# A change to a kernel

A Trainium2 kernel in raw Bass. Each change is traced through the code before it is run; then its result is given, and at the end why.

## The inputs

From the reference program:

~~~python
D_MODEL = 1024
BATCH = 1
SEQ = 1024
DEPTH = 1
DEC_BATCH = 8
DEC_SEQ = 4
PAST_LEN = 4096
PAGE_SIZE = 128
MIX_WIDTH = D_MODEL
N_ATT_HEADS = 4
ATT_HEAD_DIM = MIX_WIDTH // (4 * N_ATT_HEADS)
ATT_V_DIM = 2 * ATT_HEAD_DIM
ATT_WIDTH = N_ATT_HEADS * ATT_V_DIM
QK_WIDTH = N_ATT_HEADS * 2 * ATT_HEAD_DIM
CONV_WIDTH = MIX_WIDTH - ATT_WIDTH
CONV_K = 3
PROJ_WIDTH = 2 * QK_WIDTH + ATT_WIDTH + 3 * CONV_WIDTH
NUM_BUCKETS = 32
MAX_DISTANCE = 128
PEER_HEADS = 8
PEER_N_KEYS = 128
PEER_N_EXPERTS = PEER_N_KEYS * PEER_N_KEYS
PEER_TOPK = 16
PEER_KEY_DIM = 256
PEER_HALF = PEER_KEY_DIM // 2
PEER_BLOCK = 128
QUERY_BLOCK = 128
LN_EPS = 1e-5
DEEPNORM_ALPHA = (2.0 * DEPTH) ** 0.25
DEEPNORM_BETA = (8.0 * DEPTH) ** -0.25
kernel_name = "hybrid_diffattn_shortconv_peer_decode_step"
~~~

The reference program's inputs, by name, type and shape:

~~~text
x_prompt: float32 [1, 1024, 1024]
x_sample: float32 [8, 4, 1024]
cache_k: float32 [1, 320, 128, 4, 2, 64]
cache_v: float32 [1, 320, 128, 4, 128]
state_conv: float32 [1, 8, 2, 512]
page_table: int32 [8, 32]
c_prompt: float32 [1, 1024]
c_sample: float32 [8, 1024]
rel_bias: float32 [32, 4]
w_ada: float32 [1, 1024, 6144]
b_ada: float32 [1, 6144]
w_in: float32 [1, 1024, 3072]
lambda_q1: float32 [1, 64]
lambda_k1: float32 [1, 64]
lambda_q2: float32 [1, 64]
lambda_k2: float32 [1, 64]
subln_w: float32 [1, 128]
conv_w: float32 [1, 3, 512]
w_out: float32 [1, 1024, 1024]
ln1_g: float32 [1, 1024]
ln1_b: float32 [1, 1024]
w_pq: float32 [1, 1024, 2048]
sub_keys: float32 [1, 8, 2, 128, 128]
peer_u: float32 [1, 16384, 1024]
peer_v: float32 [1, 16384, 1024]
ln2_g: float32 [1, 1024]
ln2_b: float32 [1, 1024]
~~~

## The kernel

This version passes the check below. Parts that the changes do not touch are left out, as marked.

~~~python
import math
from contextlib import ExitStack
import numpy as np
import concourse.bass as bass
from concourse import mybir
F32 = mybir.dt.float32
U32 = mybir.dt.uint32
I32 = mybir.dt.int32
ALU = mybir.AluOpType
ACT = mybir.ActivationFunctionType
AX = mybir.AxisListType.X
ds = bass.ds
P = 128
D = 1024
KD = D // P
SEQ = 1024
TILES = SEQ // P
NB, NT = 8, 4
NS = NB * NT
NC = 1 + NB
H, DH, DV = 4, 64, 128
AW = H * DV
PAGES = 32
POOL = 320
# ... lines 25 to 34 left out
BANK = 512
# ... lines 36 to 41 left out
def take(eng, sem, n=1):
    eng.wait_ge(sem, n)
    eng.sem_inc(sem, -n)
class Steps:
    def __init__(self, eng, sem):
        self.eng, self.sem, self.n = eng, sem, 0
# ... lines 48 to 50 left out
    def done(self):
        self.eng.wait_ge(self.sem, self.n)
    def reset(self):
        if self.n:
            self.done()
            self.eng.sem_inc(self.sem, -self.n)
            self.n = 0
    def tell(self, *sems):
        self.done()
        for s in sems:
            self.eng.sem_inc(s, 1)
def flat(ap):
    return ap.rearrange("p a n -> p (a n)")
def over(ap, n):
    return ap.unsqueeze(2).to_broadcast([ap.shape[0], ap.shape[1], n])
def build(nc, A):
    with ExitStack() as top:
# ... lines 68 to 75 left out
        def sbuf(stack, name, shape, dt=F32):
            return stack.enter_context(nc.sbuf_tensor("sb_" + name, shape, dt))
        psum = top.enter_context(nc.psum_tensor("psum", [P, 8, BANK], F32))
# ... lines 79 to 82 left out
        ident = sbuf(top, "ident", [P, P])
# ... lines 84 to 89 left out
        with ExitStack() as mid:
# ... lines 91 to 93 left out
            o_att = sbuf(mid, "o_att", [P, TILES + 1, AW])
            o_convT = sbuf(mid, "o_convT", [P, H, SEQ + NS])
# ... lines 96 to 108 left out
def condition(nc, A, sem, sbuf, psum, mod_dram, ident, sel, ones, modT, lam, eps, **_):
    NBLK, SL = 12, 3
    with ExitStack() as st:
# ... lines 112 to 126 left out
        with nc.Block() as block:
            @block.sync
            def _(sp):
                sp.dma_start(c[0:1, :], A["c_prompt"]).then_inc(consts, 16)
                sp.dma_start(c[1:NC, :], A["c_sample"]).then_inc(consts, 16)
                sp.dma_start(ident[:], A["const_ident"]).then_inc(consts, 16)
# ... lines 133 to 135 left out
                with sp.Fori(0, NBLK // SL) as i:
                    for u in range(SL):
                        take(sp, w_free[u])
                        sp.dma_start(w[:, u], w_v[:, :, ds((i * SL + u) * BANK, BANK)]).then_inc(w_land[u], 16)
                        sp.dma_start(b[:, u, :], A["b_ada"][:, ds((i * SL + u) * BANK, BANK)]).then_inc(w_land[u], 16)
# ... lines 141 to 144 left out
            def _(act):
# ... lines 146 to 148 left out
                nc.scalar.copy(cT[:], psum[:, 2, 0:KD * NC].rearrange("p (k c) -> p k c", k=KD)).then_inc(cT_sbuf, 1)
                with act.Fori(0, NBLK // 6) as i:
                    for n in range(6):
                        take(act, m_psum[n % 2])
                        act.sem_inc(w_free[n % SL], 1)
                        nc.scalar.copy(mod[:, ds((i * 6 + n) * BANK, BANK)], psum[0:NC, n % 2, :]).then_inc(m_free[n % 2], 1)
# ... lines 155 to 212 left out
def project(nc, A, sem, sbuf, psum, ident, modT, qT, kT, v, o_convT, **_):
    with ExitStack() as outer, ExitStack() as st:
# ... lines 215 to 233 left out
        def tiles(eng, body):
            with eng.Fori(0, TILES // 2) as i:
                for u in range(2):
                    body(u, i * 2 + u)
            body(0, None)
        with nc.Block() as block:
            @block.sync
            def _(sp):
                sp.dma_start(w[:, :, 0:2 * AW], w_v[:, :, 0:2 * AW]).then_inc(S["w_land"], 16)
                sp.dma_start(w[:, :, 2 * AW:3 * AW], w_v[:, :, 2 * AW:3 * AW]).then_inc(S["w_land"], 16)
                def body(u, t):
                    take(sp, D2["x_free"][u])
                    if t is None:
                        sp.dma_start(x[0:NS, u, :], xs).then_inc(D2["x_land"][u], 16)
                    else:
                        sp.dma_start(x[:, u, :], flat(x_t[:, ds(t, 1), :])).then_inc(D2["x_land"][u], 16)
# ... lines 250 to 255 left out
                def body(u, t):
                    n = NS if t is None else P
                    take(pe, D2["x_land"][u], 16)
                    take(pe, D2["xT_free"][0])
                    for k in range(KD):
                        ins = nc.tensor.transpose(psum[:, k // 4, (k % 4) * P:(k % 4) * P + n],
                                                  x[0:n, u, k * P:(k + 1) * P], ident[0:n, 0:n])
                    ins.then_inc(D2["xT_ready"][0], 1)
                    take(pe, D2["hT_ready"][u])
                    for j in range(3):
                        take(pe, D2["proj_free"][0])
                        for k in range(KD):
                            ins = nc.tensor.matmul(psum[0:n, 2 + j, :], hTt[:, u, k, 0:n], w[:, k, j * AW:(j + 1) * AW],
                                                   start=(k == 0), stop=(k == KD - 1))
                        ins.then_inc(D2["proj_ready"][0], 1)
                    take(pe, D2["qk_ready"][u])
                    take(pe, D2["qkT_free"][0])
                    for j in range(2 * H):
                        ins = nc.tensor.transpose(psum[:, 5 + j // 4, (j % 4) * P:(j % 4) * P + n],
                                                  qk[0:n, u, j * P:(j + 1) * P], ident[0:n, 0:n])
                    ins.then_inc(D2["qkT_psum"][0], 1)
                tiles(pe, body)
            @block.scalar
            def _(act):
# ... lines 280 to 282 left out
                def body(u, t):
                    n = NS if t is None else P
                    at = SEQ if t is None else t * P
                    for j in range(3):
                        take(act, D2["proj_ready"][0])
                        if j == 0:
                            take(act, D2["stored"][u], 32)
                        if j < 2:
                            step(nc.scalar.copy(qk[0:n, u, j * AW:(j + 1) * AW], psum[0:n, 2 + j, :]))
                        else:
                            step(nc.scalar.copy(vo[0:n, u, :], psum[0:n, 2 + j, :]))
                        step.tell(D2["proj_free"][0])
                        if j == 1:
                            act.sem_inc(D2["qk_ready"][u], 1)
                    if t is None:
                        act.dma_start(ks_out, qk[0:NS, u, AW:2 * AW]).then_inc(D2["stored"][u], 16)
                        act.dma_start(vs_out, vo[0:NS, u, :]).then_inc(D2["stored"][u], 16)
                        step(nc.scalar.copy(v[0:NS, TILES, :], vo[0:NS, u, :]))
                    else:
                        act.dma_start(flat(k_out[:, ds(t, 1), :]), qk[:, u, AW:2 * AW]).then_inc(D2["stored"][u], 16)
                        act.dma_start(flat(v_out[:, ds(t, 1), :]), vo[:, u, :]).then_inc(D2["stored"][u], 16)
                        step(nc.scalar.copy(flat(v[:, ds(t, 1), :]), vo[:, u, :]))
                    take(act, D2["qkT_psum"][0])
                    src = psum[:, 5:7, :].rearrange("p b (h n) -> p b h n", h=H)
                    step(nc.scalar.mul(qT[:, :, ds(at, n)], src[:, 0, :, 0:n], DH ** -0.5))
                    step(nc.scalar.copy(kT[:, :, ds(at, n)], src[:, 1, :, 0:n]))
                    step.tell(D2["qkT_free"][0])
                    step.reset()
# ... lines 311 to 319 left out
                def body(u, t):
                    take(dve, D2["xT_ready"][0])
                    if t is not None:
                        for k in range(KD):
                            src = psum[:, k // 4, (k % 4) * P:(k % 4 + 1) * P]
                            step(nc.vector.tensor_scalar(hTt[:, u, k, :], src, modT[:, 1, k, 0:1], modT[:, 0, k, 0:1],
                                                         ALU.mult, ALU.add))
                        step.tell(D2["hT_ready"][u], D2["xT_free"][0], D2["x_free"][u])
                        step(nc.vector.tensor_copy(hT[:, :, ds(t * P, P)], hTt[:, u]))
                    else:
                        for k in range(KD):
                            src = psum[:, k // 4, (k % 4) * P:(k % 4) * P + NS].rearrange("p (b t) -> p b t", t=NT)
                            dst = hTt[:, u, k, 0:NS].rearrange("p (b t) -> p b t", t=NT)
                            step(nc.vector.tensor_tensor(dst, src, over(modT[:, 1, k, 1:NC], NT), ALU.mult))
                        step.done()
                        for k in range(KD):
                            dst = hTt[:, u, k, 0:NS].rearrange("p (b t) -> p b t", t=NT)
                            step(nc.vector.tensor_tensor(dst, dst, over(modT[:, 0, k, 1:NC], NT), ALU.add))
                        step.tell(D2["hT_ready"][u], D2["xT_free"][0])
                        step(nc.vector.tensor_copy(hT[:, :, SEQ:SEQ + NS], hTt[:, u, :, 0:NS]))
                    step.reset()
                tiles(dve, body)
        st.close()
        conv(nc, A, sem, sbuf, psum, hT, o_convT)
def conv(nc, A, sem, sbuf, psum, hT, o_convT):
    with ExitStack() as st:
# ... lines 346 to 364 left out
        with nc.Block() as block:
            @block.sync
            def _(sp):
# ... lines 368 to 373 left out
                with sp.Fori(0, H) as c:
                    for j in range(3):
                        take(sp, free[j])
                        sp.dma_start(w[:, j], w_v[:, :, ds(c * P + COL[j], P)]).then_inc(land[j], 16)
# ... lines 378 to 400 left out
            def _(act):
                with act.Fori(0, H) as c:
                    for part, (at, n) in enumerate(PARTS):
# ... lines 404 to 408 left out
                        nc.scalar.copy(gc[:, at:at + n], where(part, 0)).then_inc(gc_ready, 1)
            @block.vector
            def _(dve):
# ... lines 412 to 417 left out
                with dve.Fori(0, H) as c:
# ... lines 419 to 444 left out
                    step(nc.vector.tensor_copy(zslast[:, ds(c, 1)].rearrange("p a b r -> p (a b) r"), zs[:, :, NT:NT + 2]))
                    step.reset()
                dve.sem_inc(last_ready, 1)
def prompt_attention(nc, A, sem, sbuf, psum, toep_dram, ident, ones, lam, qT, kT, v, o_att, **_):
    with ExitStack() as st:
# ... lines 450 to 452 left out
        bias = sbuf(st, "bias_now", [P, H, SEQ])
        e = sbuf(st, "scores", [P, 2, 2, SEQ])
        wgt = sbuf(st, "weights", [P, SEQ])
        wT = sbuf(st, "weightsT", [P, TILES, P])
        mx, nmx = sbuf(st, "row_max", [P, 2, 2]), sbuf(st, "neg_max", [P, 2, 2])
        z, rz = sbuf(st, "row_sum", [P, 2, 2]), sbuf(st, "row_scale", [P, 2])
        names = ("staged_pe staged_dve stage_free s_ready s_free e_ready p_ready w_ready w_free wT_psum wT_free wT_ready "
                 "o_ready o_free").split()
        T = {n: sem("at_" + n) for n in names}
        dve_c, act_c, pool_c = sem("at_dve"), sem("at_act"), sem("at_pool")
        def tiles(eng, body):
            for nb in (1, 2):
                with eng.Fori(0, TILES // 2) as i:
                    body(i + (nb - 1) * (TILES // 2), nb)
        with nc.Block() as block:
            @block.gpsimd
            def _(pool):
                step = Steps(pool, pool_c)
                def body(t, nb):
                    take(pool, T["stage_free"])
                    step(nc.gpsimd.tensor_copy(q_now[:], qT[:, :, ds(t * P, P)]))
                    step(nc.gpsimd.tensor_copy(bias[:, :, 0:nb * BANK], strip[:, :, ds(SEQ - t * P, nb * BANK)]))
                    step.tell(T["staged_pe"], T["staged_dve"])
                    step.reset()
                tiles(pool, body)
            @block.tensor
            def _(pe):
# ... lines 480 to 482 left out
                pe.sem_inc(T["o_free"], 1)
                def scores(h, nb):
                    take(pe, T["s_free"])
                    for m in range(2):
                        for b in range(nb):
                            ins = nc.tensor.matmul(psum[:, 2 * m + b, :], q_now[m * DH:(m + 1) * DH, h, :],
                                                   kT[m * DH:(m + 1) * DH, h, b * BANK:(b + 1) * BANK], start=True, stop=True)
                    ins.then_inc(T["s_ready"], 1)
                def values(h, nb):
                    take(pe, T["w_ready"])
                    take(pe, T["wT_free"])
                    for j in range(4 * nb):
                        ins = nc.tensor.transpose(psum[:, 4 + j // 4, (j % 4) * P:(j % 4 + 1) * P],
                                                  wgt[:, j * P:(j + 1) * P], ident[:])
                    ins.then_inc(T["wT_psum"], 1)
                    take(pe, T["wT_ready"])
                    if h == 0:
                        take(pe, T["o_free"])
                    for j in range(4 * nb):
                        ins = nc.tensor.matmul(psum[:, 6, h * DV:(h + 1) * DV], wT[:, j, :], v[:, j, h * DV:(h + 1) * DV],
# ... lines 503 to 505 left out
                def body(t, nb):
                    take(pe, T["staged_pe"])
                    scores(0, nb)
                    for h in range(H):
                        if h + 1 < H:
                            scores(h + 1, nb)
                        values(h, nb)
                tiles(pe, body)
            @block.vector
            def _(dve):
                step = Steps(dve, dve_c)
                dve.sem_inc(T["stage_free"], 1)
                def biased(h, nb):
                    take(dve, T["s_ready"])
                    u = h % 2
                    for m in range(2):
                        step(nc.vector.tensor_tensor_reduce(
                            e[:, u, m, 0:nb * BANK], flat(psum[:, 2 * m:2 * m + nb, :]), bias[:, h, 0:nb * BANK], 1.0, MASKED,
                            ALU.add, ALU.max, mx[:, u, m:m + 1]))
                    step.done()
                    step(nc.vector.tensor_scalar(nmx[:, u, :], mx[:, u, :], -1.0, None, ALU.mult))
# ... lines 527 to 529 left out
                def combined(h, nb):
# ... lines 531 to 534 left out
                    step(nc.vector.tensor_tensor(rz[:, 1:2], rz[:, 1:2], lam[:, 1:2], ALU.mult))
                    step.done()
                    step(nc.vector.tensor_scalar(e[:, u, 1, 0:nb * BANK], e[:, u, 1, 0:nb * BANK], rz[:, 1:2], None, ALU.mult))
                    step.done()
                    take(dve, T["w_free"])
                    step(nc.vector.scalar_tensor_tensor(out=wgt[:, 0:nb * BANK], in0=e[:, u, 0, 0:nb * BANK], scalar=rz[:, 0:1],
                                                        in1=e[:, u, 1, 0:nb * BANK], op0=ALU.mult, op1=ALU.add))
                    step.tell(T["w_ready"])
                def body(t, nb):
                    take(dve, T["staged_dve"])
                    biased(0, nb)
                    for h in range(H):
                        if h + 1 < H:
                            biased(h + 1, nb)
                        combined(h, nb)
                    step.reset()
                tiles(dve, body)
            @block.scalar
            def _(act):
                step = Steps(act, act_c)
                def exps(h, nb):
                    take(act, T["e_ready"])
                    u = h % 2
                    for m in range(2):
                        step(nc.scalar.activation(e[:, u, m, 0:nb * BANK], e[:, u, m, 0:nb * BANK], ACT.Exp,
                                                  bias=nmx[:, u, m:m + 1], accum_out=z[:, u, m:m + 1]))
                    step.tell(T["p_ready"])
                def turned(h, nb):
                    take(act, T["wT_psum"])
                    act.sem_inc(T["w_free"], 1)
                    step(nc.scalar.copy(wT[:, 0:4 * nb, :].rearrange("p j n -> p (j n)"), flat(psum[:, 4:4 + nb, :])))
                    step.tell(T["wT_ready"], T["wT_free"])
                def body(t, nb):
                    exps(0, nb)
                    for h in range(H):
                        if h + 1 < H:
                            exps(h + 1, nb)
                        turned(h, nb)
                    take(act, T["o_ready"])
                    step(nc.scalar.copy(flat(o_att[:, ds(t, 1), :]), psum[:, 6, :]))
                    step.tell(T["o_free"])
                    step.reset()
                tiles(act, body)
def toeplitz(nc, A, sem, sbuf, psum, toep_dram, strip):
    with ExitStack() as st:
# ... lines 580 to 585 left out
        cuts = [(a, min(BANK, TOEP - a)) for a in range(0, TOEP, BANK)]
        with nc.Block() as block:
# ... lines 588 to 600 left out
            def _(pe):
                pe.wait_ge(wide, 1)
                pe.wait_ge(land, 32)
                for h in range(H):
                    if h >= 2:
                        pe.wait_ge(ev, h - 1)
                    for n, (a, w) in enumerate(cuts):
# ... lines 608 to 618 left out
            def _(act):
                for h in range(H):
                    act.wait_ge(ps, h + 1)
                    f = psum[:, 4 * (h % 2):4 * (h % 2) + 4, :].rearrange("p b n -> p (b n)")[:, 0:TOEP]
                    nc.scalar.copy(rows[:, h, :], f).then_inc(ev, 1)
def sample_attention(nc, A, sem, sbuf, psum, ident, lam, qT, kT, v, o_att, **_):
    R = H * 2 * NT
    CH = 4
    NCH = PAGES // CH
    WROW = 2 + AW + NB * R
    with ExitStack() as st:
        pt = sbuf(st, "page_table", [1, NB * PAGES], I32)
        kp = sbuf(st, "k_pages", [P, 2, CH, AW])
        vp = sbuf(st, "v_pages", [P, 2, CH, AW])
        kpT = sbuf(st, "k_pagesT", [P, 2, H, CH * P])
# ... lines 634 to 642 left out
        vb = sbuf(st, "v_new", [NT, NB, AW])
        vb_now = sbuf(st, "v_new_now", [NT, AW])
        sc = sbuf(st, "scores_s", [R, PAST + NT])
        pT = sbuf(st, "probsT", [P, PAGES + 1, R])
# ... lines 647 to 650 left out
        om = sbuf(st, "o_masked", [R, AW])
        zero = sbuf(st, "zeros_s", [R, NS + AW])
        T = {n: sem("sa_" + n) for n in
             ("tab small q_ready bias_psum setup k_free0 k_free1 k_land0 k_land1 v_free0 v_free1 v_land0 v_land1 "
              "kT_act kT_dve kT_done_act kT_done_dve kT_free_act kT_free_dve s_ready s_free s_copied q_now max_ready "
              "exp_ready z_ready pT_psum pT_ready pT_free o_psum om_ready om_free sum_ready").split()}
        dve_c, act_c = sem("sa_dve"), sem("sa_act")
        EXPS, VSLOT = NCH // 2, 3
        def exp_cols(p):
            return slice(p * 2 * BANK, (p + 1) * 2 * BANK + (NT if p == EXPS - 1 else 0))
        def samples(eng, body):
            body(0, None)
            with eng.Fori(0, NB - 1) as i:
                body(i + 1, i)
            body(None, NB - 1)
        with nc.Block() as block:
            @block.sync
            def _(sp):
                sp.dma_start(pt[:], A["page_table"].rearrange("(a b) n -> a (b n)", a=1)).then_inc(T["tab"], 16)
                sp.dma_start(rel[0:BUCKETS, :], A["rel_bias"]).then_inc(T["small"], 16)
                sp.dma_start(hot[:], A["const_tail"]).then_inc(T["small"], 16)
                sp.dma_start(rows[:], A["const_rows"]).then_inc(T["small"], 16)
                for b in range(NB):
                    sp.dma_start(vb[:, b, :], v[b * NT:(b + 1) * NT, TILES, :]).then_inc(T["small"], 16)
                sp.wait_ge(T["tab"], 16)
                cache_k = A["cache_k"][0].rearrange("g p h m d -> g p (h m d)")
                cache_v = A["cache_v"][0].rearrange("g p h d -> g p (h d)")
# ... lines 678 to 687 stand in the diff
                            load(cache_k, kp, "k", b, c)
                        if prev is not None and c >= NCH // 2:
                            for j in range(2):
                                load(cache_v, vp, "v", prev, 2 * (c - NCH // 2) + j)
                samples(sp, body)
            @block.tensor
            def _(pe):
# ... lines 695 to 709 left out
                def turn_keys(c):
                    u = c % 2
                    take(pe, T[f"k_land{u}"], 16 * CH)
                    for h in range(H):
                        who = "act" if h % 2 else "dve"
                        take(pe, T[f"kT_free_{who}"])
                        for g in range(CH):
                            ins = nc.tensor.transpose(psum[:, h, g * P:(g + 1) * P], kp[:, u, g, h * P:(h + 1) * P], ident[:])
# ... lines 718 to 726 left out
                def score_new(b):
                    take(pe, T["s_free"])
                    for h in range(H):
                        ins = nc.tensor.matmul(psum[0:R, 4, 0:NT], q_now[:, h, :], kT[:, h, ds(b * NT + SEQ, NT)],
                                               start=(h == 0), stop=(h == H - 1))
                    ins.then_inc(T["s_ready"], 1)
                def turn_probs(g):
# ... lines 734 to 736 left out
                    for j in range(8 if g < EXPS else 1):
# ... lines 738 to 740 left out
                        ins = nc.tensor.transpose(psum[0:n, 5, col:col + R], ex[:, at:at + n], ident[0:R, 0:R])
                    ins.then_inc(T["pT_psum"], 1)
                def values(c):
                    take(pe, T[f"v_land{c % 2}"], 16 * CH)
                    if c % 2 == 0:
                        take(pe, T["pT_ready"])
                    for g in range(CH):
                        ins = nc.tensor.matmul(psum[0:R, 7, :], pT[:, c * CH + g, :], vp[:, c % 2, g, :],
                                               start=(c == 0 and g == 0), stop=False)
                    ins.then_inc(T[f"v_free{c % 2}"], 1)
                def body(b, prev):
                    if b is not None:
                        take(pe, T["q_now"])
                        turn_keys(0)
                    for c in range(NCH):
                        if b is not None:
                            if c + 1 < NCH:
                                turn_keys(c + 1)
                            score(c)
                        if prev is not None:
                            if 1 <= c <= EXPS + 1:
                                turn_probs(c - 1)
                            if VSLOT <= c < VSLOT + NCH // 2:
                                values(2 * (c - VSLOT))
                                values(2 * (c - VSLOT) + 1)
                            if c == VSLOT + NCH // 2 - 1:
                                take(pe, T["pT_ready"])
                                nc.tensor.matmul(psum[0:R, 7, :], pT[0:NT, PAGES, :], vb_now[:],
                                                 start=False, stop=True).then_inc(T["o_psum"], 1)
                    if b is not None:
                        score_new(b)
                    if prev is not None:
                        take(pe, T["om_ready"])
                        nc.tensor.matmul(psum[0:NS, 6, :], comb[:], om[:], start=False, stop=False,
                                         skip_group_check=True).then_inc(T["om_free"], 1)
# ... lines 776 to 780 left out
            def _(act):
                step = Steps(act, act_c)
                act.wait_ge(T["setup"], 1)
                def copy_keys(c):
                    for h in (1, 3):
# ... lines 786 to 788 left out
                        step(nc.scalar.copy(kpT[:, c % 2, h, :], psum[:, h, :]))
                        step.tell(T["kT_done_act"], T["kT_free_act"])
                def body(b, prev):
                    if b is not None:
                        copy_keys(0)
                    for c in range(NCH):
                        if b is not None and c + 1 < NCH:
                            copy_keys(c + 1)
                        if prev is not None and c < EXPS:
                            if c == 0:
                                take(act, T["max_ready"])
                            s = exp_cols(c)
                            step(nc.scalar.activation(ex[:, s], sc[:, s], ACT.Exp, bias=nmx[:], accum_out=z[:, c:c + 1]))
                            step.tell(*([T["exp_ready"]] + ([T["z_ready"]] if c == EXPS - 1 else [])))
                        if b is not None:
                            take(act, T["s_ready"])
                            step(nc.scalar.activation(sc[:, c * BANK:(c + 1) * BANK], psum[0:R, 4, :], ACT.Identity, bias=far[:]))
                            step.tell(T["s_free"], T["s_copied"])
                    if b is not None:
                        take(act, T["s_ready"])
                        step(nc.scalar.activation(sc[:, PAST:PAST + NT], psum[0:R, 4, 0:NT], ACT.Identity, bias=far[:]))
                        step.tell(T["s_free"], T["s_copied"])
                    step.reset()
                samples(act, body)
                act.wait_ge(T["sum_ready"], 1)
                nc.scalar.copy(o_att[0:NS, TILES, :], psum[0:NS, 6, :]).then_inc(act_c, 1)
                act.wait_ge(act_c, 1)
            @block.vector
            def _(dve):
# ... lines 818 to 827 left out
                for h in range(H):
                    for m in range(2):
                        part = slice(m * DH, (m + 1) * DH)
                        r = h * 2 * NT + m * NT
                        step(nc.vector.tensor_copy(q_all[part, :, h, r:r + NT],
                                                   qT[part, h, SEQ:SEQ + NS].rearrange("p (b t) -> p b t", t=NT)))
# ... lines 834 to 838 left out
                step(nc.vector.tensor_scalar(coef[:], rows[:, 1:2], lam[0:R, 1:2], rows[:, 0:1], ALU.mult, ALU.add))
                step.tell(T["setup"], T["setup"])
                step.reset()
                mask, combs = rows[:, 2:2 + AW], rows[:, 2 + AW:].rearrange("p (b n) -> p b n", b=NB)
# ... lines 843 to 847 left out
                def body(b, prev):
                    if b is not None:
                        step(nc.vector.tensor_copy(q_now[:], q_all[:, ds(b, 1)].rearrange("p a h r -> p (a h) r")))
                        step.tell(T["q_now"])
                        copy_keys(0)
                    if prev is not None:
                        step(nc.vector.tensor_copy(vb_now[:], vb[:, ds(prev, 1), :].rearrange("p a n -> p (a n)")))
                    for c in range(NCH):
                        if b is not None and c + 1 < NCH:
                            copy_keys(c + 1)
                        if b is not None:
                            take(dve, T["s_copied"])
                            if c < NCH - 1:
                                step(nc.vector.tensor_reduce(mxs[:, c:c + 1], sc[:, c * BANK:(c + 1) * BANK], AX, ALU.max))
                        if prev is not None and 1 <= c <= EXPS + 1:
# ... lines 863 to 867 left out
                            else:
                                step(nc.vector.tensor_copy(pT[0:NT, PAGES, :], psum[0:NT, 5, 0:R]))
                            step.tell(T["pT_ready"], T["pT_free"])
                        if prev is not None and c == EXPS + 1:
                            take(dve, T["z_ready"])
                            step(nc.vector.tensor_reduce(rz[:], z[:], AX, ALU.add))
# ... lines 874 to 876 left out
                            step(nc.vector.tensor_tensor(rz[:], rz[:], coef[:], ALU.mult))
                            step.done()
                            take(dve, T["om_free"])
                            step(nc.vector.tensor_scalar(comb[:], combs[:, ds(prev, 1), :].rearrange("p a n -> p (a n)"),
                                                         rz[:], None, ALU.mult))
                    if prev is not None:
                        take(dve, T["o_psum"])
                        step(nc.vector.tensor_tensor(om[:], psum[0:R, 7, :], mask, ALU.mult))
                        step.tell(T["om_ready"])
                    if b is not None:
                        take(dve, T["s_copied"])
                        step(nc.vector.tensor_tensor(sc[:, PAST - P:], sc[:, PAST - P:], tail[:], ALU.add))
                        step.done()
                        step(nc.vector.tensor_reduce(mxs[:, NCH - 1:NCH], sc[:, (NCH - 1) * BANK:], AX, ALU.max))
# ... lines 891 to 893 left out
                        step(nc.vector.tensor_scalar(nmx[:], mx[:], -1.0, None, ALU.mult))
                        step.tell(T["max_ready"])
                    step.reset()
# ... lines 897 to 899 left out
def bcast_rows(nc, psum, bank, lhsT, row_ap):
    for n in range(2):
        ins = nc.tensor.matmul(psum[:, bank + n, :], lhsT, row_ap[:, n * BANK:(n + 1) * BANK], start=True, stop=True)
    return ins
def mix(nc, A, sem, sbuf, psum, x1_dram, h2_dram, mod_dram, gate2, ident, sel, ones, eps, o_att, o_convT, **_):
    with ExitStack() as st:
        w = sbuf(st, "w_out", [P, KD, D])
        mod = sbuf(st, "mod_rest", [NC, 4 * D])
        gate = sbuf(st, "gate1", [P, 2, D])
        sc2, sh2 = sbuf(st, "scale2", [P, 2, D]), sbuf(st, "shift2", [P, 2, D])
        lnr = sbuf(st, "ln1_rows", [1, 2, D])
        lng = sbuf(st, "ln1", [P, 2, D])
# ... lines 912 to 921 stand in the diff
        h2 = sbuf(st, "h2_out", [P, 2, D])
        bn, ag, sd = sbuf(st, "bn1", [P, 2, 6]), sbuf(st, "ag1", [P, 2]), sbuf(st, "sd1", [P, 1])
# ... lines 924 to 929 stand in the diff
        h2_t = h2_dram[0:SEQ, :].rearrange("(t p) d -> p t d", p=P)
# ... lines 931 to 941 stand in the diff
                sp.dma_start(lnr[:, 0, :], A["ln1_g"]).then_inc(T["small"], 16)
                sp.dma_start(lnr[:, 1, :], A["ln1_b"]).then_inc(T["small"], 16)
                sp.dma_start(subr[:], A["subln_w"]).then_inc(T["small"], 16)
                sp.dma_start(mod[:], mod_dram[:, GATE1 * D:]).then_inc(T["small"], 16)
                sp.dma_start(w[:], A["w_out"][0].rearrange("(k p) n -> p k n", p=P)).then_inc(T["w_land"], 16)
                def body(u, t):
                    take(sp, T[f"x_free{u}"])
                    if t is None:
# ... lines 950 to 973 stand in the diff
                for n, (lhsT, row, _) in enumerate(ROWS):
                    if n >= 2:
                        take(pe, T["rows_free"])
                    bcast_rows(nc, psum, 4 + 2 * (n % 2), lhsT, row).then_inc(T["rows_psum"], 1)
# ... lines 978 to 998 stand in the diff
                for n in range(len(ROWS) + 1):
                    take(act, T["rows_psum"])
                    if n < len(ROWS):
                        step(nc.scalar.copy(ROWS[n][2], flat(psum[:, 4 + 2 * (n % 2):6 + 2 * (n % 2), :])))
                    else:
                        step(nc.scalar.mul(sub[:], psum[:, 4, 0:DV], 1.0 - LAM_INIT))
                    step.tell(T["rows_free"])
                step.tell(T["rows_ready"])
# ... lines 1007 to 1020 stand in the diff
                    take(act, T[f"x1_ready{u}"])
                    if t is None:
                        for g in range(P // NS):
                            rows = slice(SEQ + g * NS, SEQ + (g + 1) * NS)
                            act.dma_start(x1_dram[rows, :], x1[0:NS, u, :]).then_inc(T[f"stored{u}"], 16)
                            act.dma_start(h2_dram[rows, :], h2[0:NS, u, :]).then_inc(T[f"stored{u}"], 16)
                    else:
# ... lines 1028 to 1049 stand in the diff
                    step(nc.vector.reciprocal(rt[0:n, :], rt[0:n, :]))
# ... lines 1051 to 1062 stand in the diff
                                                        op0=ALU.mult, op1=ALU.add))
                    step.tell(T[f"x_free{u}"])
                    for c in range(2):
                        step(nc.vector.bn_stats(bn[0:n, c, :], t1[0:n, c * BANK:(c + 1) * BANK]))
                    step.done()
                    step(nc.vector.bn_aggr(ag[0:n, :], bn[0:n].rearrange("p a b -> p (a b)")))
                    step.tell(T["var_ready"])
                    take(dve, T["sd_ready"])
                    step(nc.vector.reciprocal(sd[0:n, :], sd[0:n, :]))
                    step.done()
                    step(nc.vector.tensor_scalar(t1[0:n, :], t1[0:n, :], ag[0:n, 0:1], sd[0:n, :], ALU.subtract, ALU.mult))
                    step.done()
                    step(nc.vector.tensor_tensor(t1[0:n, :], t1[0:n, :], lng[0:n, 0, :], ALU.mult))
                    step.done()
                    take(dve, T[f"stored{u}"], 32)
                    step(nc.vector.tensor_tensor(x1[0:n, u, :], t1[0:n, :], lng[0:n, 1, :], ALU.add))
                    step.done()
                    s = int(t is None)
                    step(nc.vector.tensor_tensor(h2[0:n, u, :], x1[0:n, u, :], sc2[0:n, s, :], ALU.mult))
                    step.done()
# ... lines 1083 to 1089 stand in the diff
    USES = SEL // RING
    with ExitStack() as st:
        w = sbuf(st, "w_pq", [P, KD, HP * P])
        subT = sbuf(st, "sub_keysT", [P, HP, PK])
        ring = sbuf(st, "ring", [P, RING, 2 * D])
        stage = sbuf(st, "index_stage", [P, 4, GROUP], U32)
        e_all = sbuf(st, "experts", [P, TILES + 1, SEL], U32)
        g_all = sbuf(st, "gates", [P, TILES + 1, SEL])
# ... lines 1098 to 1115 left out
        T = {n: sem("pr_" + n) for n in
             ("w_land consts rows_psum rows_free rows_ready sub_psum sub_free setup_pe "
              "hsel_land hsel_free_pe hsel_free_act hsel_now hT_psum hT_ready qp_psum qp_ready qT_psum qT_ready sc_psum sc_ready sc_free "
              "e_ready staged hcur_ready hcur_free dots_ready dots_free diag_ready diag_free f_psum f_free f_ready "
              "gx_ready gx_done g_ready var_ready sd_ready y_ready y_stored xres_land xres_free w_free").split()}
# ... lines 1121 to 1127 left out
        def run(eng, expert, select, finish=lambda t, c: None, tidy=lambda: None):
# ... lines 1129 to 1139 left out
            with eng.Fori(1, TILES - 1) as t:
                beside(t, t - 1, t + 1)
            beside(TILES - 1, TILES - 2, None)
            beside(None, TILES - 1, "none")
# ... lines 1144 to 1146 left out
        def index(t):
            return TILES if t is None else t
        def groups_of(t):
            return GROUPS // COPIES if t is None else GROUPS
        with nc.Block() as block:
            @block.sync
            def _(sp):
# ... lines 1154 to 1159 left out
                def select(t, c):
                    if c == 0:
                        take(sp, T["hsel_free_pe"])
                        take(sp, T["hsel_free_act"])
                        sp.dma_start(h_sel[:], flat(h2_t[:, ds(index(t), 1), :])).then_inc(T["hsel_land"], 16)
                def store(t):
# ... lines 1166 to 1168 left out
                    else:
                        sp.dma_start(flat(y_t[:, ds(t, 1), :]), f[:]).then_inc(T["y_stored"], 16)
                def residual(t):
                    take(sp, T["xres_free"])
                    sp.dma_start(x_res[:], flat(x1_t[:, ds(index(t), 1), :])).then_inc(T["xres_land"], 16)
# ... lines 1174 to 1176 left out
                with sp.Fori(0, TILES - 2) as i:
# ... lines 1178 to 1181 left out
                store(TILES - 2)
                residual(TILES - 1)
                store(TILES - 1)
# ... lines 1185 to 1188 left out
            def _(pool):
                step = Steps(pool, pool_c)
                def expert(t, c):
# ... lines 1192 to 1195 left out
                    for s in range(GROUP):
                        take(pool, slot_free[(c * GROUP + s) % RING])
                        if s == 0:
                            src = e_all[:, ds(index(t), 1), c * GROUP:(c + 1) * GROUP]
                            step(nc.gpsimd.tensor_copy(stage[:, c % 4, :], flat(src)))
# ... lines 1201 to 1205 left out
                run(pool, expert, lambda t, c: None, tidy=step.reset)
            @block.tensor
            def _(pe):
# ... lines 1209 to 1216 left out
                for j in range(HP):
                    ins = nc.tensor.transpose(psum[:, 4 + j // 4, (j % 4) * PK:(j % 4 + 1) * PK], qT[:, j, :], ident[:])
# ... lines 1219 to 1221 left out
                def expert(t, c):
# ... lines 1223 to 1227 left out
                    for s in range(GROUP):
                        take(pe, T["diag_ready"])
                        slot = (c * GROUP + s) % RING
                        for n in range(2):
                            ins = nc.tensor.matmul(psum[:, n, :], diag[:, c % 2, s, :], ring[:, slot, D + n * BANK:D + (n + 1) * BANK],
# ... lines 1233 to 1237 left out
                def select(t, c):
                    if c == 0:
                        take(pe, T["hsel_land"], 16)
                        for k in range(KD):
                            ins = nc.tensor.transpose(psum[:, 2 + k // 4, (k % 4) * P:(k % 4 + 1) * P], h_sel[:, k * P:(k + 1) * P], ident[:])
                        ins.then_inc(T["hT_psum"], 1)
                    elif c <= 8:
# ... lines 1245 to 1247 left out
                        for k in range(4 * half, 4 * half + 4):
                            ins = nc.tensor.matmul(psum[:, 4 + n, :], hT[:, k, :], w[:, k, n * BANK:(n + 1) * BANK],
# ... lines 1250 to 1252 left out
                    elif c in (9, 10):
# ... lines 1254 to 1258 left out
                        for j in range(8):
                            hp = (c - 9) * 8 + j
                            ins = nc.tensor.transpose(psum[:, 2 + j // 4, (j % 4) * P:(j % 4 + 1) * P], sc[:, hp, :], ident[:])
# ... lines 1262 to 1270 left out
            def _(act):
                step = Steps(act, act_c)
                act.wait_ge(T["rows_psum"], 1)
                step(nc.scalar.copy(lng[:, 0], flat(psum[:, 0:2, :])))
                step(nc.scalar.copy(lng[:, 1], flat(psum[:, 2:4, :])))
                step(nc.scalar.copy(subT[:].rearrange("p j n -> p (j n)"), flat(psum[:, 4:8, :])))
                step.tell(T["rows_ready"], T["hsel_free_act"])
                step.reset()
                def expert(t, c):
# ... lines 1280 to 1282 left out
                    if c == 0:
                        take(act, T["hcur_free"])
                        take(act, T["g_ready"])
                        step(nc.scalar.copy(h_cur[:], h_sel[:]))
# ... lines 1287 to 1291 left out
                    for s in range(GROUP):
                        k = c * GROUP + s
                        step(nc.scalar.activation(wgt[:, u, s:s + 1], act_g[:, u, s:s + 1], ACT.Copy,
                                                  scale=g_all[:, ds(index(t), 1), k:k + 1].rearrange("p a b -> p (a b)")))
                    step.done()
                    take(act, T["diag_free"])
                    for s in range(GROUP):
                        nc.scalar.activation(diag[:, u, s, :], (fold if t is None else ident)[:], ACT.Copy,
                                             scale=wgt[:, u, s:s + 1]).then_inc(T["diag_ready"], 1)
                    if c == last:
# ... lines 1302 to 1304 left out
                        step(nc.scalar.copy(f[:], flat(psum[:, 0:2, :])))
                        step.tell(T["f_ready"], T["f_free"])
                def select(t, c):
                    if c == 0:
                        take(act, T["hT_psum"])
                        act.sem_inc(T["hsel_free_pe"], 1)
                        step(nc.scalar.copy(hT[:].rearrange("p k n -> p (k n)"), flat(psum[:, 2:4, :])))
                        step.tell(T["hT_ready"])
                    elif c in (2, 4, 6, 8):
# ... lines 1314 to 1317 left out
                        step(nc.scalar.copy(sc[:, 4 * n:4 * n + 4, :].rearrange("p j n -> p (j n)"), psum[:, 4 + n, :]))
# ... lines 1319 to 1506 left out
    for name, shape in _OUTS.items():
# ... lines 1508 to 1511 left out
~~~

## The check

Each version is built for the chip and then run in the instruction-level simulator with its race detector on. The run must end, and the outputs must be finite and agree with the reference within bounds. A version can fail by a data race, a semaphore race, a deadlock, NaN or inf, wrong values, a read of memory that it has not written, or a refusal by the build. The simulator fills memory that was never written with NaN and refuses most reads of bytes that still belong to an earlier tile.

## Change 1, to the kernel above

~~~diff
--- before.py
+++ after.py
@@ -678,10 +678,11 @@
                 def load(cache, slots, x, b, c):
                     u = c % 2
                     take(sp, T[f"{x}_free{u}"])
-                    with sp.Fori(0, CH) as g:
-                        page = sp.value_load(pt[0:1, ds(g + (b * PAGES + c * CH), 1)], min_val=0, max_val=POOL - 1)
-                        sp.dma_start(slots[:, u, ds(g, 1), :].rearrange("p a n -> p (a n)"),
-                                     cache[ds(page, 1)].rearrange("a p n -> (a p) n")).then_inc(T[f"{x}_land{u}"], 16)
+                    pages = [sp.value_load(pt[0:1, ds(b * PAGES + (c * CH + g), 1)], min_val=0, max_val=POOL - 1)
+                             for g in range(CH)]
+                    for g, page in enumerate(pages):
+                        sp.dma_start(slots[:, u, g, :], cache[ds(page, 1)].rearrange("a p n -> (a p) n"))\
+                            .then_inc(T[f"{x}_land{u}"], 16)
                 def body(b, prev):
                     for c in range(NCH):
                         if b is not None:
@@ -912,10 +913,10 @@
         subr = sbuf(st, "subln_row", [1, DV])
         sub = sbuf(st, "subln", [P, DV])
         x = sbuf(st, "x_res", [P, 2, D])
-        o_now = sbuf(st, "o_now", [P, AW])
-        c_now = sbuf(st, "oc_now", [P, H, P])
-        sq = sbuf(st, "o_sq", [P, AW])
-        oT = sbuf(st, "oT", [P, H, P])
+        o_now = sbuf(st, "o_now", [P, 2, AW])
+        c_now = sbuf(st, "oc_now", [P, 2, H, P])
+        sq = sbuf(st, "o_sq", [P, 2, AW])
+        oT = sbuf(st, "oT", [P, 2, H, P])
         ss, rt = sbuf(st, "ss", [P, H]), sbuf(st, "rt", [P, H])
         t1 = sbuf(st, "t1", [P, D])
         x1 = sbuf(st, "x1_out", [P, 2, D])
@@ -924,6 +925,7 @@
         T = {n: sem("mx_" + n) for n in
              ("w_land small rows_psum rows_free staged o_free x_land0 x_land1 x_free0 x_free1 ss_ready rt_ready on_ready "
               "oT_psum oT_ready mix_psum mix_free var_ready sd_ready rows_ready x1_ready0 x1_ready1 stored0 stored1").split()}
+        TURN = (0, 5)
         dve_c, act_c, pool_c = sem("mx_dve"), sem("mx_act"), sem("mx_pool")
         x_t = A["x_prompt"][0].rearrange("(t p) d -> p t d", p=P)
         x1_t = x1_dram[0:SEQ, :].rearrange("(t p) d -> p t d", p=P)
@@ -931,11 +933,18 @@
         ROWS = [(sel[:, s], mod[:, (kind - GATE1) * D:(kind - GATE1 + 1) * D], dst[:, s])
                 for kind, dst in ((GATE1, gate), (SCALE2, sc2), (SHIFT2, sh2), (GATE2, gate2)) for s in range(2)]
         ROWS += [(ones[0:1, :], lnr[:, j, :], lng[:, j]) for j in range(2)]
-        def tiles(eng, body):
-            with eng.Fori(0, TILES // 2) as i:
+        def tiles(eng, ahead, rest):
+            ahead(0, 0)
+            with eng.Fori(0, TILES // 2 - 1) as i:
                 for u in range(2):
-                    body(u, i * 2 + u)
-            body(0, None)
+                    ahead(1 - u, i * 2 + (u + 1))
+                    rest(u, i * 2 + u)
+            for t in (TILES - 2, TILES - 1):
+                ahead(1 - t % 2, t + 1 if t + 1 < TILES else None)
+                rest(t % 2, t)
+            rest(0, None)
+        def nothing(u, t):
+            pass
         with nc.Block() as block:
             @block.sync
             def _(sp):
@@ -950,24 +959,24 @@
                         sp.dma_start(x[0:NS, u, :], A["x_sample"].rearrange("b t d -> (b t) d")).then_inc(T[f"x_land{u}"], 16)
                     else:
                         sp.dma_start(x[:, u, :], flat(x_t[:, ds(t, 1), :])).then_inc(T[f"x_land{u}"], 16)
-                tiles(sp, body)
+                tiles(sp, nothing, body)
             @block.gpsimd
             def _(pool):
                 step = Steps(pool, pool_c)
                 def body(u, t):
                     take(pool, T["o_free"])
                     if t is None:
-                        step(nc.gpsimd.tensor_copy(o_now[0:NS, :], o_att[0:NS, TILES, :]))
-                        step(nc.gpsimd.tensor_copy(c_now[:, :, 0:NS], o_convT[:, :, SEQ:SEQ + NS]))
+                        step(nc.gpsimd.tensor_copy(o_now[0:NS, u, :], o_att[0:NS, TILES, :]))
+                        step(nc.gpsimd.tensor_copy(c_now[:, u, :, 0:NS], o_convT[:, :, SEQ:SEQ + NS]))
                     else:
-                        step(nc.gpsimd.tensor_copy(o_now[:], flat(o_att[:, ds(t, 1), :])))
-                        step(nc.gpsimd.tensor_copy(c_now[:], o_convT[:, :, ds(t * P, P)]))
+                        step(nc.gpsimd.tensor_copy(o_now[:, u, :], flat(o_att[:, ds(t, 1), :])))
+                        step(nc.gpsimd.tensor_copy(c_now[:, u], o_convT[:, :, ds(t * P, P)]))
                     step.tell(T["staged"])
                     step.reset()
-                tiles(pool, body)
+                tiles(pool, body, nothing)
             @block.tensor
             def _(pe):
-                pe.sem_inc(T["o_free"], 1)
+                pe.sem_inc(T["o_free"], 2)
                 pe.sem_inc(T["x_free0"], 1)
                 pe.sem_inc(T["x_free1"], 1)
                 pe.wait_ge(T["small"], 64)
@@ -978,21 +987,23 @@
                 take(pe, T["rows_free"])
                 nc.tensor.matmul(psum[:, 4, 0:DV], ones[0:1, :], subr[:], start=True, stop=True).then_inc(T["rows_psum"], 1)
                 pe.wait_ge(T["w_land"], 16)
-                def body(u, t):
+                def turn(u, t):
                     n = NS if t is None else P
                     take(pe, T["on_ready"])
                     for h in range(H):
-                        ins = nc.tensor.transpose(psum[:, 0, h * P:h * P + n], sq[0:n, h * P:(h + 1) * P], ident[0:n, 0:n])
+                        ins = nc.tensor.transpose(psum[:, TURN[u], h * P:h * P + n], sq[0:n, u, h * P:(h + 1) * P], ident[0:n, 0:n])
                     ins.then_inc(T["oT_psum"], 1)
+                def product(u, t):
+                    n = NS if t is None else P
                     take(pe, T["mix_free"])
                     take(pe, T["oT_ready"])
                     for k in range(KD):
-                        lhsT = oT[:, k, 0:n] if k < H else c_now[:, k - H, 0:n]
+                        lhsT = oT[:, u, k, 0:n] if k < H else c_now[:, u, k - H, 0:n]
                         for c in range(2):
-                            ins = nc.tensor.matmul(psum[0:n, 1 + c, :], lhsT, w[:, k, c * BANK:(c + 1) * BANK],
+                            ins = nc.tensor.matmul(psum[0:n, 1 + 2 * u + c, :], lhsT, w[:, k, c * BANK:(c + 1) * BANK],
                                                    start=(k == 0), stop=(k == KD - 1))
                     ins.then_inc(T["mix_psum"], 1)
-                tiles(pe, body)
+                tiles(pe, turn, product)
             @block.scalar
             def _(act):
                 step = Steps(act, act_c)
@@ -1007,14 +1018,17 @@
                 act.sem_inc(T["stored0"], 32)
                 act.sem_inc(T["stored1"], 32)
                 step.reset()
-                def body(u, t):
+                def ahead(u, t):
                     n = NS if t is None else P
                     take(act, T["ss_ready"])
                     step(nc.scalar.activation(rt[0:n, :], ss[0:n, :], ACT.Sqrt, bias=eps[0:n, :], scale=1.0 / DV))
                     step.tell(T["rt_ready"])
                     take(act, T["oT_psum"])
-                    step(nc.scalar.copy(oT[:, :, 0:n], psum[:, 0, :].rearrange("p (h n) -> p h n", h=H)[:, :, 0:n]))
+                    step(nc.scalar.copy(oT[:, u, :, 0:n], psum[:, TURN[u], :].rearrange("p (h n) -> p h n", h=H)[:, :, 0:n]))
                     step.tell(T["oT_ready"])
+                    step.reset()
+                def rest(u, t):
+                    n = NS if t is None else P
                     take(act, T["var_ready"])
                     step(nc.scalar.activation(sd[0:n, :], ag[0:n, 1:2], ACT.Sqrt, bias=eps[0:n, :]))
                     step.tell(T["sd_ready"])
@@ -1028,22 +1042,22 @@
                         act.dma_start(flat(x1_t[:, ds(t, 1), :]), x1[:, u, :]).then_inc(T[f"stored{u}"], 16)
                         act.dma_start(flat(h2_t[:, ds(t, 1), :]), h2[:, u, :]).then_inc(T[f"stored{u}"], 16)
                     step.reset()
-                tiles(act, body)
+                tiles(act, ahead, rest)
                 act.wait_ge(T["stored0"], 32 * (P // NS))
                 act.wait_ge(T["stored1"], 32)
             @block.vector
             def _(dve):
                 step = Steps(dve, dve_c)
-                dve.sem_inc(T["mix_free"], 1)
+                dve.sem_inc(T["mix_free"], 2)
                 dve.wait_ge(T["rows_ready"], 1)
                 step(nc.vector.tensor_scalar(sc2[:], sc2[:], 1.0, None, ALU.add))
                 step.reset()
-                def body(u, t):
+                def ahead(u, t):
                     n = NS if t is None else P
                     take(dve, T["staged"])
                     for h in range(H):
-                        o = o_now[0:n, h * DV:(h + 1) * DV]
-                        step(nc.vector.tensor_tensor_reduce(sq[0:n, h * DV:(h + 1) * DV], o, o, 1.0, 0.0, ALU.mult, ALU.add,
+                        o = o_now[0:n, u, h * DV:(h + 1) * DV]
+                        step(nc.vector.tensor_tensor_reduce(sq[0:n, u, h * DV:(h + 1) * DV], o, o, 1.0, 0.0, ALU.mult, ALU.add,
                                                             ss[0:n, h:h + 1]))
                     step.tell(T["ss_ready"])
                     take(dve, T["rt_ready"])
@@ -1051,12 +1065,15 @@
                     step.done()
                     for h in range(H):
                         s = slice(h * DV, (h + 1) * DV)
-                        step(nc.vector.scalar_tensor_tensor(out=sq[0:n, s], in0=o_now[0:n, s], scalar=rt[0:n, h:h + 1],
+                        step(nc.vector.scalar_tensor_tensor(out=sq[0:n, u, s], in0=o_now[0:n, u, s], scalar=rt[0:n, h:h + 1],
                                                             in1=sub[0:n, :], op0=ALU.mult, op1=ALU.mult))
                     step.tell(T["on_ready"])
+                    step.reset()
+                def rest(u, t):
+                    n = NS if t is None else P
                     take(dve, T["mix_psum"])
                     dve.sem_inc(T["o_free"], 1)
-                    step(nc.vector.tensor_tensor(t1[0:n, :], flat(psum[0:n, 1:3, :]), gate[0:n, int(t is None), :], ALU.mult))
+                    step(nc.vector.tensor_tensor(t1[0:n, :], flat(psum[0:n, 1 + 2 * u:3 + 2 * u, :]), gate[0:n, int(t is None), :], ALU.mult))
                     step.tell(T["mix_free"])
                     take(dve, T[f"x_land{u}"], 16)
                     step(nc.vector.scalar_tensor_tensor(out=t1[0:n, :], in0=x[0:n, u, :], scalar=ALPHA, in1=t1[0:n, :],
@@ -1083,7 +1100,7 @@
                     step(nc.vector.tensor_tensor(h2[0:n, u, :], h2[0:n, u, :], sh2[0:n, s, :], ALU.add))
                     step.tell(T[f"x1_ready{u}"])
                     step.reset()
-                tiles(dve, body)
+                tiles(dve, ahead, rest)
 def peer(nc, A, sem, sbuf, psum, x1_dram, h2_dram, ident, ones, eps, gate2, **_):
     GROUPS = SEL // GROUP
     COPIES = P // NS
~~~

### Trace

1. The hunks in order.
- `load` in `sample_attention`: the `Fori` over four pages becomes four `value_load`s and then four DMAs into `slots[:, u, g, :]`. Semaphores `{x}_free{u}` and `{x}_land{u}`.
- `o_now`, `c_now`, `sq` and `oT` gain a dimension of 2.
- `TURN = (0, 5)` names the PSUM banks for the transposes.
- `tiles(eng, ahead, rest)` runs `ahead` one tile before `rest`.
- SP: `body` becomes `rest`. Pool: `body` becomes `ahead`, with slot `u`.
- PE: `o_free` starts at 2, `body` splits into `turn` and `product`, and the product goes to banks `1 + 2u` and `2 + 2u`.
- ACT: splits into `ahead` (rt, oT) and `rest` (sd, stores), with an added reset.
- DVE: `mix_free` starts at 2, and it splits into `ahead` (squares, norm) and `rest`.

2. Page loads. The index was `g + (b * PAGES + c * CH)` and is now `b * PAGES + (c * CH + g)`. For b=0, c=0 it gives 0..3; for b=7, c=7 it gives 252..255, inside the 256 columns of `pt`. `pt` is covered by `sp.wait_ge(T["tab"], 16)`. Each DMA moves [128, 512] on both sides. Four completions of 16 add 64, which `take(pe, T[f"k_land{u}"], 16 * CH)` takes whole, so no partial count is trusted. The slot is guarded by `take(sp, T[f"{x}_free{u}"])` ahead of all four.

3. Could four live page values per call be too many? Statically there are 8 calls in the first body, 16 in the loop and 8 in the last, so 128 `value_load`s stand in the program instead of 32 inside loops. Each value is dead after its DMA. No printed line gives a register limit, and the Trainium skill does not say; it remains a residual build risk, not a finding.

4. The tile schedule. `ahead(0, 0)` comes first. The loop runs i = 0..2: at i=0 it runs ahead(1,1), rest(0,0), ahead(0,2), rest(1,1); at i=2 it runs ahead(1,5), rest(0,4), ahead(0,6), rest(1,5). Then t=6 gives ahead(1,7), rest(0,6); t=7 gives ahead(0,None), rest(1,7); the end is rest(0,None). Each of nine tiles gets one `ahead` and one `rest` with the same u. `t = 0` passes as an integer and is not None. SP keeps its old tile order with `nothing`.

5. Pool staging. `o_free` starts at 2, so tiles 0 and 1 are staged without help. Could tile 2 overwrite slot 0 early? The third take needs the DVE's `dve.sem_inc(T["o_free"], 1)`, which follows `take(dve, T["mix_psum"])` of tile 0. By then PE has read `c_now[:, 0]`, and DVE has closed its reads of `o_now[:, 0]` through `step.tell(T["on_ready"])`. DVE also took `staged` for tile 1 before that increment, so both initial tokens are spent and only the DVE increment can meet the third wait. For the last tile, slot 0 is freed by rest(0,6).

6. `staged` can reach 2 before DVE takes it. Both increments come from Pool in order after its copies are done, so the first wait is always met by the first one.

7. `sq` and the transposes. DVE writes `sq[:, 0]` again in ahead(0,2). That follows rest(0,0), whose `mix_psum` comes from product(0), behind turn(0) on PE; MATMULs complete in program order there, so the read is over. PE overwrites bank 0 in turn(2) only after product(0), which took `oT_ready` of tile 0, told after the ACT copy was done. Bank 5 has the same argument with product(1) before turn(3).

8. Could `oT_ready` mislead product(0)? ACT may have told tiles 0 and 1, giving 2; the increments are in ACT order and tile 0 is the earlier, so the take of 1 covers slot 0. `oT[:, 0]` is rewritten by ACT ahead(0,2), after ACT rest(0,0), whose `var_ready` stands behind DVE's take of `mix_psum`. That closes the read by product(0).

9. Product banks. u=0 uses banks 1 and 2, u=1 uses 3 and 4, and transposes use 0 and 5: all disjoint. `mix_free` starts at 2; product(2) takes the third token, which needs rest(0,0) to finish reading banks 1 and 2 (`step.tell(T["mix_free"])`). product(1) would wait on turn(2), hence on DVE ahead(2) after rest(0), so `mix_psum` never exceeds 1. Each bank holds one accumulation group opened by `start=(k == 0)`, so `has_written` bits cleared there (the Trainium skill's PSUM page) belong to no other open group.

10. The setup rows use banks 4 to 7, which now overlap TURN[1]=5 and the product's bank 4. Does anything keep turn(1) or product(1) off them? ACT tells `rows_ready` after all row copies, including `sub` from bank 4. DVE runs `dve.wait_ge(T["rows_ready"], 1)` before any `on_ready`, and PE's turn takes `on_ready`. The chain ACT to DVE to PE orders every row read before the first mix write. Closed.

11. Single buffers `ss` and `rt`. DVE writes `ss` for tile t+1 after taking `rt_ready` of t, told when ACT's read was done. ACT writes `rt` for t+1 after `ss_ready` of t+1, which follows the DVE's completed reads at `on_ready` of t. `ag`, `sd`, `bn` and `t1` are used only in `rest`, in the old order; rest(t+1) rewrites `ag` after DVE took `sd_ready` of t.

12. Deadlock. Starting up: Pool stages 0 and 1; DVE ahead(0) to ACT `rt_ready` to DVE `on_ready` to PE turn(0) to ACT oT; then the same for tile 1; PE product(0) to DVE rest(0) to ACT rest(0) to DVE to the stores. Every engine orders ahead(t+1) before rest(t), so each waits only on something earlier in the common order. At the end ahead(None) needs `o_free` from rest(6), already past.

13. `Steps` counts. Both halves end in `step.reset()` on ACT and DVE, so `n` is 0 at each loop edge. The split functions each define `n` where used. The final `stored0` is still 128 = 32 * 4 from tile None, with tile 6's 32 taken by rest(0,None).

14. Space. The four doubled buffers add 8 KiB per partition. Printed mix buffers come to about 133 KiB, with `o_att` and `o_convT` 34.5 KiB, about 168 KiB before a few long-lived tensors; the usable size is about 208 KiB. Not near the limit.

15. Weighing. The riskiest new access is bank 5 and bank 4 reuse after the setup rows, closed by `dve.wait_ge(T["rows_ready"], 1)` ahead of `on_ready`. Next is slot reuse of `c_now`, closed by `o_free` after `mix_psum`. The unresolved point is only how the build handles many page values. The forecast is a pass.

Verdict before the run: it passes the check (chance of passing: 80 in 100).

### Result

The version passed the check.

## Why change 1 passed

A near version failed with a data race:

~~~text
RaceCondition: Single-core race (core 0)
WRITE(sb_o_sq) without proper synchronization with prior op READ(sb_o_sq) which is PE instruction #3152, but this WRITE is only synchronized with PE instructions through #3151.
Prior Instruction I-6080 :  PE Matmult out=[dt.float32@psum_set:[[4096, 128], [1, 128]]] in=[dt.float32@sb_ident_set:[[128, 128], [1, 128]], dt.float32@sb_o_sq_set:[[512, 128], [1, 128]]] start_tensor_calc=True stop_tensor_calc=True is_transpose=True tile_size=(128, 128) tile_position=(0, 0) 
[cut]
~~~

From that version to this one:

~~~diff
--- before.py
+++ after.py
@@ -916,5 +916,5 @@
         o_now = sbuf(st, "o_now", [P, 2, AW])
         c_now = sbuf(st, "oc_now", [P, 2, H, P])
-        sq = sbuf(st, "o_sq", [P, AW])
+        sq = sbuf(st, "o_sq", [P, 2, AW])
         oT = sbuf(st, "oT", [P, 2, H, P])
         ss, rt = sbuf(st, "ss", [P, H]), sbuf(st, "rt", [P, H])
@@ -992,5 +992,5 @@
                     take(pe, T["on_ready"])
                     for h in range(H):
-                        ins = nc.tensor.transpose(psum[:, TURN[u], h * P:h * P + n], sq[0:n, h * P:(h + 1) * P], ident[0:n, 0:n])
+                        ins = nc.tensor.transpose(psum[:, TURN[u], h * P:h * P + n], sq[0:n, u, h * P:(h + 1) * P], ident[0:n, 0:n])
                     ins.then_inc(T["oT_psum"], 1)
                 def product(u, t):
@@ -1027,4 +1027,5 @@
                     step(nc.scalar.copy(oT[:, u, :, 0:n], psum[:, TURN[u], :].rearrange("p (h n) -> p h n", h=H)[:, :, 0:n]))
                     step.tell(T["oT_ready"])
+                    step.reset()
                 def rest(u, t):
                     n = NS if t is None else P
@@ -1057,5 +1058,5 @@
                     for h in range(H):
                         o = o_now[0:n, u, h * DV:(h + 1) * DV]
-                        step(nc.vector.tensor_tensor_reduce(sq[0:n, h * DV:(h + 1) * DV], o, o, 1.0, 0.0, ALU.mult, ALU.add,
+                        step(nc.vector.tensor_tensor_reduce(sq[0:n, u, h * DV:(h + 1) * DV], o, o, 1.0, 0.0, ALU.mult, ALU.add,
                                                             ss[0:n, h:h + 1]))
                     step.tell(T["ss_ready"])
@@ -1065,7 +1066,8 @@
                     for h in range(H):
                         s = slice(h * DV, (h + 1) * DV)
-                        step(nc.vector.scalar_tensor_tensor(out=sq[0:n, s], in0=o_now[0:n, u, s], scalar=rt[0:n, h:h + 1],
+                        step(nc.vector.scalar_tensor_tensor(out=sq[0:n, u, s], in0=o_now[0:n, u, s], scalar=rt[0:n, h:h + 1],
                                                             in1=sub[0:n, :], op0=ALU.mult, op1=ALU.mult))
                     step.tell(T["on_ready"])
+                    step.reset()
                 def rest(u, t):
                     n = NS if t is None else P
~~~

The schedule now runs `ahead(1 - u, ...)` before `rest(u, ...)`, so after `on_ready` for tile 0 the DVE starts tile 1's `tensor_tensor_reduce` into `sq` with only `take(dve, T["staged"])` in front. That wait names Pool's copies and says nothing of PE's transposes of tile 0. The declaration `sq = sbuf(st, "o_sq", [P, 2, AW])`, with index `u` at each access, sends tile 1 to the other slot. Slot 0 is rewritten in `ahead(0, 2)`, after `rest(0, 0)` took `mix_psum`; that increment sits on product(0), behind turn(0) on PE, and the Trainium skill's TensorE page says MATMULs complete in program order.

The near version kept one `[P, AW]` buffer. Its message names exactly this: a WRITE of `sb_o_sq` against a READ by PE Matmult I-6080 (`is_transpose=True`), ordered only through #3151 and not #3152. Likely the writer is tile 1's `tensor_tensor_reduce`; the message does not print it. Before the change, the next tile's write stood after the DVE's `take(dve, T["mix_psum"])`, which protected the single buffer.

The rule is the message's: a write must be ordered after the earlier read. The `step.reset()` at the end of `ahead` also differs, on ACT after `oT_ready` and on DVE after `on_ready`; it waits only on the engine's own count and does not order the write after PE's read, and its effect alone was not run.

On a chip. No chip run of this version is shown, and a pass in the simulator leaves that open.

The trace in hindsight. Step 7 decided it: it follows `sq[:, 0]` from turn(0) through product(0) and `mix_psum` to the rewrite in `ahead(0, 2)`. Step 9 is false where it says "`mix_psum` never exceeds 1": at the end PE runs turn(None), product(7), product(None) with no turn between the products. The ninth `mix_free` token comes from rest(6), so both products can finish before the DVE takes tile 7, and the count can be 2. The banks differ (3 and 4 against 1 and 2) and PE increments in order, so it is harmless. Step 3 left the 128 `value_load`s open as builder behaviour; the pass settles that the build accepts them. Step 15 ranks bank reuse as riskiest, while the run shows `sq` as a place that does break.

To carry over. When a stage is moved one tile ahead, list each buffer that another engine reads and check that the next tile's write still stands behind a wait covering that read, or goes to another slot whose reuse does.
